# A change to a kernel

A Trainium2 kernel in Tile for eight cores. Each change is traced through the code before it is run; then its result is given, and at the end why.

## The inputs

From the reference program:

~~~python
D_MODEL = 1024
BATCH = 1
SEQ = 256
DEPTH = 2
N_HEADS = 16
HEAD_DIM = D_MODEL // N_HEADS
N_MIXERS = 2
DILATED_GROUPS = ((128, 1), (512, 4), (2048, 16))
N_DIL_GROUPS = len(DILATED_GROUPS)
N_KV_HEADS = 4
Q_PER_KV = N_HEADS // N_KV_HEADS
Q_BLOCK = 128
GRID_W = 64
ROPE_THETA = 10000.0
D_FF = (7 * D_MODEL) // 2
N_EXPERTS = 8
TOP_K = 2
N_MOD = 6
EPS = 1e-6
NEG_INF = -1e30
kernel_name = 'hybrid_dilated_axial_moe_encoder'
_drawn_inputs = setup_float32
def setup_float32(seed: int = 0) -> dict:
    key = jax.random.key(0)
    ks = jax.random.split(key, 18)
    f32 = jnp.float32
    D = D_MODEL
    def nrm(k, shape, fan_in):
        return jax.random.normal(k, shape, f32) * (fan_in ** -0.5)
    return {
        'x': jax.random.normal(ks[0], (BATCH, SEQ, D), f32),
        'c': jax.random.normal(ks[1], (BATCH, D), f32),
        'mod_w': nrm(ks[2], (DEPTH, D, N_MOD * D), D),
        'mod_b': 0.02 * jax.random.normal(ks[3], (DEPTH, N_MOD * D), f32),
        'norm_g': 1.0 + 0.02 * jax.random.normal(ks[4], (DEPTH, 4, D), f32),
        'l0_w_in': nrm(ks[5], (D, N_DIL_GROUPS * 3 * D), D),
        'l0_w_out': nrm(ks[6], (D, D), D),
        'l0_ffn_w_gate': nrm(ks[7], (D, D_FF), D),
        'l0_ffn_w_up': nrm(ks[8], (D, D_FF), D),
        'l0_ffn_w_down': nrm(ks[9], (D_FF, D), D_FF),
        'l1_w_in': nrm(ks[10], (D, D + 2 * N_KV_HEADS * HEAD_DIM), D),
        'l1_q_norm_g': 1.0 + 0.02 * jax.random.normal(ks[11], (HEAD_DIM,), f32),
        'l1_k_norm_g': 1.0 + 0.02 * jax.random.normal(ks[12], (HEAD_DIM,), f32),
        'l1_w_out': nrm(ks[13], (D, D), D),
        'l1_router_w': nrm(ks[14], (D, N_EXPERTS), D),
        'l1_exp_w_gate': nrm(ks[15], (N_EXPERTS, D, D_FF), D),
        'l1_exp_w_up': nrm(ks[16], (N_EXPERTS, D, D_FF), D),
        'l1_exp_w_down': nrm(ks[17], (N_EXPERTS, D_FF, D), D_FF),
    }
def setup_float32(seed=0):
    import zlib
    import numpy as np
    out = dict(_drawn_inputs(seed))
    spreads = {}
    factors = {'l1_q_norm_g': 3.654, 'l1_k_norm_g': 3.653}
    for name, (base, spread) in spreads.items():
        noise = np.random.default_rng([zlib.crc32(name.encode()), seed]).standard_normal(out[name].shape)
        drawn = base * np.exp(spread * noise) if base else spread * noise
        out[name] = __import__('jax').numpy.asarray(drawn.astype(out[name].dtype))
    for name, factor in factors.items():
        out[name] = (out[name] * factor).astype(out[name].dtype)
    return out
def setup_inputs():
    return {k: jnp.asarray(v).astype(jnp.bfloat16) for k, v in setup_float32(0).items()}
~~~

## The kernel

This version passes the check below. Parts that the changes do not touch are left out, as marked.

~~~python
import numpy as np
import concourse.bass as bass
from concourse import mybir
from concourse.dve_ops import TENSOR_MUL_SAT
F32, F16, BF = mybir.dt.float32, mybir.dt.float16, mybir.dt.bfloat16
AF = mybir.ActivationFunctionType
ALU = mybir.AluOpType
AX = mybir.AxisListType
RG = [list(range(8))]
D, T, DFF, FS = 1024, 256, 3584, 448
EPS = 1e-6
PERM = np.array([2 * (p % 128) + p // 128 for p in range(256)])
def input_shard_spec():
    ax = ("core_a", "core_b", "hbm")
    return {
        "l0_ffn_w_gate": (None, ax),
        "l0_ffn_w_up": (None, ax),
        "l0_ffn_w_down": (ax, None),
        "l1_exp_w_gate": (None, None, ax),
        "l1_exp_w_up": (None, None, ax),
        "l1_exp_w_down": (None, ax, None),
    }
def _tables():
# ... lines 24 to 27 left out
    for qt in range(2):
# ... lines 29 to 33 left out
        ):
            d = np.abs(q - k[None, :])
            ok = (d <= win) & (d % dil == 0)
            dist[qt, :, lo:lo + len(k)] = np.where(ok, d, 1e30)
    slopes = np.exp2(-8.0 * np.arange(1, 17) / 16).astype(np.float32)
    nsl = np.zeros((8, 128, 2), np.float32)
# ... lines 40 to 62 left out
def kernel(tc, ins, outs):
# ... lines 64 to 71 left out
    def act(**kw):
        i = nc.scalar.activation(**kw)
        if table["load"] is not None:
            tc.add_manual_dep(i.ins, table["load"].ins.name, order_dep, reason="table")
        table["last"] = i
        return i
    def use_table(name):
        i = nc.scalar.preload_act_table_set(name)
        if table["last"] is not None:
            tc.add_manual_dep(i.ins, table["last"].ins.name, order_dep, reason="table")
        table["load"] = i
    def after(i, j):
        tc.add_manual_dep(i.ins, j.ins.name, order_dep, reason="order")
        return i
    def gated(i, j):
        tc.add_manual_dep(i.ins, j.ins.name, sync_dep, reason="gate")
        return i
    wq, plan, depth = [], [], [4]
    def wdma(out, in_, gate=None):
        i = nc.sync.dma_start(out=out, in_=in_)
        if len(wq) >= depth[0]:
            tc.add_manual_dep(i.ins, wq[-depth[0]].ins.name, sync_dep, reason="pace")
        if gate is not None:
            tc.add_manual_dep(i.ins, gate.ins.name, sync_dep, reason="gate")
        wq.append(i)
        return i
    def emit(n, gate=None):
        while n and plan:
            n -= 1
            p = plan.pop(0)
            if callable(p):
                p = p()
                plan[0:0] = p[1:]
                p = p[0]
            wdma(*p, gate=gate)
# ... lines 107 to 114 left out
    ):
        def pa(shape, dt=F32):
            return psa.tile(shape, dt, name="pa", tag="pa")
        def pb(shape, dt=F32):
            return psb.tile(shape, dt, name="pb", tag="pb")
        def exchange(out, in_, pattern, gather):
            with tc.collective(replica_groups=RG, shared_outs=[out], sems=1) as cc:
                (recv,) = cc.sems
                kw = {"repeat": pattern} if gather else {"rearrange": pattern}
                inc = cc.remote_dma_broadcast_einops(out, in_, remote_sem=recv, **kw)
                cc.wait_inc(recv, inc, acquire=[out])
        use_table("natural_log_exp_and_others")
        rowsA = cst.tile([128, 128], BF, name="rowsA")
        rowsB = cst.tile([128, 128], BF, name="rowsB")
        ident = cst.tile([128, 128], F16, name="ident_s")
# ... lines 130 to 133 left out
        modw0 = wts.tile([128, 8, 256], BF, name="modw0", tag="w")
        wdma(modw0[:], ins["mod_w"][0].rearrange("(k p) n -> p k n", p=128)[:, :, bass.ds(pid * 256, 256)])
        early = wts.tile([128, 9216], BF, name="early", tag="w")
# ... lines 137 to 144 left out
        nsl = cst.tile([128, 2], F32, name="nsl_s")
        sel = cst.tile([128, 2, 32], BF, name="sel_s")
        win = wts.tile([128, 9, 8, 128], BF, name="win", tag="w")
        wv = ins["l0_w_in"].rearrange("(k p) n -> p k n", p=128)
        wdma(win[:, 0], wv[:, :, bass.ds(pid * 128, 128)])
        rem = cst.tile([128, 4, 1024], BF, name="rem")
        big = cst.tile([128, 6144], BF, name="big")
        onesb = cst.tile([128, 128], BF, name="onesb")
        nc.vector.memset(onesb[:], 1.0)
        blk1 = cst.tile([128, 128], BF, name="blk1")
        nc.vector.memset(blk1[:], 0.0)
        nc.vector.memset(blk1[0:64, 0:64], 1.0)
        nc.vector.memset(blk1[64:128, 64:128], 1.0)
        epst = cst.tile([128, 1], F32, name="epst")
        nc.vector.memset(epst[:], EPS)
        eps64 = cst.tile([128, 1], F32, name="eps64")
        nc.vector.memset(eps64[:], 64 * EPS)
        zero = cst.tile([128, 128], BF, name="zero")
        nc.gpsimd.memset(zero[:], 0.0)
        ones16 = cst.tile([128, 128], F16, name="ones16")
        nc.vector.memset(ones16[:], 1.0)
        identb = cst.tile([128, 128], BF, name="identb")
        nc.vector.tensor_copy(identb[:], ident[:])
        made = {}
        vA = cst.tile([128, 104], F32, name="vA")
        p = pa([128, 104])
        nc.tensor.matmul(p[:, 96:104], lhsT=rowsA[96:104, :], rhs=ident[96:104, 96:104], start=True, stop=True)
        cT = cst.tile([128, 8], F32, name="cT")
        nc.vector.tensor_copy(cT[:], p[:, 96:104])
        cact = cst.tile([128, 8], F16, name="cact")
        ex = wrk.tile([128, 8], F32, name="ex")
# ... lines 176 to 179 left out
        def modmm(w, nb, name):
            ps = pa([128, nb])
            for b in range(nb):
                for k in range(8):
                    made["mm"] = nc.tensor.matmul(ps[:, b:b + 1], lhsT=w[:, k, b * 128:(b + 1) * 128],
                                                  rhs=cact[:, k:k + 1], start=(k == 0), stop=(k == 7))
                    if "op" in made:
                        after(made["mm"], made["op"])
            loc = cst.tile([128, nb], F32, name=name + "l")
            made["m"] = nc.vector.tensor_copy(loc[:], ps[:])
            return loc[:]
        def modall(nb, name):
            return cst.tile([128, 8, nb], F32, name=name)
# ... lines 193 to 204 left out
        vB = cst.tile([128, 64], F32, name="vB")
# ... lines 206 to 209 left out
        cs = cst.tile([128, 2, 256], F16, name="cs_s")
        rot = cst.tile([128, 128], F16, name="rot_s")
        tri = cst.tile([128, 640], F16, name="tri_s")
        iota = tri[:, 128:640]
        rw = cst.tile([128, 8, 8], BF, name="rw")
        rowsC = cst.tile([2, 128], BF, name="rowsC")
        def addmb(src, nb, off, name):
            out = cst.tile([128, nb], F32, name=name)
            nc.vector.tensor_tensor(out=out[:], in0=src[:].rearrange("p r b -> p (r b)"), in1=vA[:, off:off + nb],
                                    op=ALU.add)
            return out
        def scale1(sc, g, name):
            out = cst.tile([128, 8], F32, name=name)
            made[name] = nc.vector.scalar_tensor_tensor(out=out[:], in0=sc, scalar=1.0, in1=g, op0=ALU.add, op1=ALU.mult)
            return out
        def prod(a, b, name):
            out = cst.tile([128, 8], F32, name=name)
            nc.vector.tensor_tensor(out=out[:], in0=a, in1=b, op=ALU.mult)
            return out
# ... lines 229 to 231 left out
        ps = pb([128, 512])
        for _ in range(6):
            after(nc.tensor.matmul(ps[:], lhsT=zero[:], rhs=modw0[:, 0:2].rearrange("p k n -> p (k n)"), start=True,
                                   stop=True), made["mm"])
        xT = cst.tile([128, 8, 32], F32, name="xT")
        diag = cst.tile([128, 2, 128], F16, name="diag")
        for q in range(2):
            junk = wrk.tile([128, 1024], BF, name="junk", tag="ms")
            ssq = wrk.tile([128, 1], F32, name="ssq")
            if q == 0:
                after(act(out=junk[:], in_=xb[:, q], func=AF.Square, accum_out=ssq[:]), made["ex"])
            else:
                after(nc.vector.tensor_tensor_reduce(out=junk[:], in0=xb[:, q], in1=xb[:, q], scale=1.0, scalar=0.0,
                                                     op0=ALU.mult, op1=ALU.add, accum_out=ssq[:]), made["m"])
            act(out=ssq[:], in_=ssq[:], func=AF.Ln, scale=1.0 / D, bias=epst[:])
# ... lines 247 to 268 left out
        tc.add_manual_dep(i.ins, made["A1"].ins.name, sync_dep, reason="after the first exchange")
        qk = cst.tile([128, 2, 3, 256], F16, name="qk")
# ... lines 271 to 280 left out
        W = {}
        def wo_rows(l):
            return ins[f"l{l}_w_out"][bass.ds(pid * 128, 128)]
        def plan_modw1():
            t = wts.tile([128, 5120], BF, name="modw1", tag="w")
            W["modw1"] = m = t[:, 0:4096].rearrange("p (k n) -> p k n", k=8)
            W["wo0"] = wo = t[:, 4096:5120]
            return [(m[:, 2 * j:2 * j + 2], mwv[0, :, 2 * j:2 * j + 2, bass.ds(pid * 512 + 2048, 512)])
                    for j in range(4)] + [(wo, wo_rows(0))]
        def plan_mid():
            t = wts.tile([128, 9216], BF, name="mid", tag="w")
            W["wo1"] = wo = t[:, 8192:9216]
            W["l1w"] = l1w = t[:, 0:2048].rearrange("p (k n) -> p k n", k=8)
            W["modw2"] = m = t[:, 2048:8192].rearrange("p (k n) -> p k n", k=8)
            l1v = ins["l1_w_in"].rearrange("(k p) n -> p k n", p=128)
            pid2 = nc.sync.snap(pid // 2)
            return [(m[:, 2 * j:2 * j + 2], mwv[1, :, 2 * j:2 * j + 2, bass.ds(pid * 768, 768)]) for j in range(4)] + [
                (l1w[:, :, 0:128], l1v[:, :, bass.ds(pid * 128, 128)]),
                (l1w[:, :, 128:192], l1v[:, :, bass.ds(pid2 * 64 + 1024, 64)]),
                (l1w[:, :, 192:256], l1v[:, :, bass.ds(pid2 * 64 + 1280, 64)]),
                (wo, wo_rows(1)),
            ]
        def plan_ffn(g, u, d, name, rems):
            def f():
                t = wts.tile([128, 10240], BF, name=name, tag="w")
# ... lines 306 to 310 left out
                    for k in range(0, 8, 2):
                        out.append((gu[:, k:k + 2, 448 * j:448 * j + 448],
                                    src.rearrange("(k p) f -> p k f", p=128)[:, k:k + 2]))
                for c in range(3):
                    out.append((dn[:, c], d[128 * c:128 * c + 128]))
                for dd, slot, half in rems:
                    out.append((rem[64 * half:64 * half + 64, slot], dd[384:448]))
                return out
            return f
        def plan_expert(e):
            dd = ins["l1_exp_w_down"]
            return plan_ffn(ins["l1_exp_w_gate"][e], ins["l1_exp_w_up"][e], dd[e], f"e{e}",
                            [(dd[e + i], e // 2, i) for i in range(2)] if e % 2 == 0 else [])
        def plan_moe():
            W["moe"] = wts.tile([128, 10240], BF, name="moe", tag="w")
            return plan_expert(5)()
        plan += [plan_modw1,
                 plan_ffn(ins["l0_ffn_w_gate"], ins["l0_ffn_w_up"], ins["l0_ffn_w_down"], "ffn0",
                          [(ins["l0_ffn_w_down"], 3, 0)]),
                 plan_mid] + [plan_expert(e) for e in range(5)] + [plan_moe, plan_expert(6), plan_expert(7)]
        emit(9)
        gated(nc.sync.dma_start(out=cs[:], in_=cs_d[:, :, :]), made["qk"])
        gated(nc.sync.dma_start(out=rot[:], in_=rot_d[:, :]), made["qk"])
        gated(nc.sync.dma_start(out=tri[:], in_=tri_d[:, :]), made["qk"])
        gated(nc.sync.dma_start(out=rw[:], in_=ins["l1_router_w"].rearrange("(k p) e -> p k e", p=128)), made["qk"])
        for j, nm in enumerate(("l1_q_norm_g", "l1_k_norm_g")):
            for hh in range(2):
                gated(nc.sync.dma_start(out=rowsC[j:j + 1, 64 * hh:64 * hh + 64],
                                        in_=ins[nm].rearrange("(o d) -> o d", o=1)), made["qk"])
        def expsum(src, neg, P, scale):
            den = wrk4.tile([128, 1], F32, name="den")
            act(out=P, in_=src, func=AF.Exp, scale=scale, bias=neg, accum_out=den[:])
            return den
        def pv(Ps, dens, O, vs):
            tps, pts = [], []
            for (q, h, hs, qs), P, den in zip(units, Ps, dens):
                n = len(vs(h, q))
                dg = wrk4.tile([128, 128], F16, name="dg")
                nc.vector.reciprocal(out=den[:], in_=den[:])
                made["dg"] = nc.vector.tensor_scalar(out=dg[:], in0=ident[:], scalar1=den[:], scalar2=None, op0=ALU.mult)
                tp = pa([128, n, 128])
                for i in range(n):
                    nc.tensor.matmul(tp[:, i], lhsT=P[:, i * 128:(i + 1) * 128], rhs=dg[:], start=True, stop=True)
                tps.append(tp)
                if len(tps) % 2:
                    continue
                for tp in tps[-2:]:
                    pt = wrk4.tile([128, n, 128], F16, name="pt")
                    if len(pts) % 2:
                        nc.scalar.copy(pt[:], tp[:])
                    else:
                        after(nc.vector.tensor_copy(pt[:], tp[:]), made["dg"])
                    pts.append(pt)
            for (q, h, hs, qs), pt in zip(units, pts):
                for i, v in enumerate(vs(h, q)):
                    made["pv"] = nc.tensor.matmul(O[hs, qs], lhsT=v, rhs=pt[:, i], start=(i == 0),
                                                  stop=(i == len(vs(h, q)) - 1), skip_group_check=True)
        units = [(q, h, slice(64 * h, 64 * h + 64), slice(128 * q, 128 * q + 128)) for q in range(2) for h in range(2)]
        Ss, Ps, dens = [], [], []
        for q, h, hs, qs in units:
            S = pa([128, 512])
            nc.tensor.matmul(S[:, 0:256], lhsT=qk[hs, 0, 0, qs], rhs=qk[hs, 1, 0, :], start=True, stop=True)
            for g in (1, 2):
                nc.tensor.matmul(S[:, 128 + 128 * g:256 + 128 * g], lhsT=qk[hs, 0, g, qs], rhs=qk[hs, 1, g, qs],
                                 start=True, stop=True)
            Ss.append(S)
        for (q, h, hs, qs), S in zip(units, Ss):
            ms = wrk.tile([128, 512], F32, name="ms", tag="ms")
            neg = wrk4.tile([128, 1], F32, name="neg")
            nc.vector.tensor_tensor_reduce(out=ms[:], in0=S[:], in1=bias[:, h, q], scale=-1.0, scalar=3.0e38,
                                           op0=ALU.add, op1=ALU.min, accum_out=neg[:])
            P = wrk4.tile([128, 512], F16, name="P")
            dens.append(expsum(ms[:], neg[:], P[:], -1.0))
            Ps.append(P)
        vt = cst.tile([128, 2, 3, 128], F16, name="vt")
# ... lines 386 to 393 left out
        O = pb([128, 256])
        hsl = lambda h: slice(64 * h, 64 * h + 64)
        pv(Ps, dens, O, lambda h, q: [vt[:, 0, 0, hsl(h)], vt[:, 1, 0, hsl(h)], vt[:, q, 1, hsl(h)], vt[:, q, 2, hsl(h)]])
        oT = cst.tile([128, 256], F16, name="oT0", tag="oT")
        made["oT"] = nc.vector.tensor_copy(oT[:], O[:])
        GG = [[None] * 2, [None] * 2]
        AA = [[None] * 2, [None] * 2]
        BB = [[None] * 2, [None] * 2]
        m2 = modall(4, "m2a")
        def mod0():
            mv = addmb(m2, 32, 16, "mv2")
            GG[0][0] = prod(mv[:, 0:8], ng(0, 1), "GG00")
            BB[0][1] = mv[:, 8:16]
            AA[0][1] = scale1(mv[:, 16:24], ng(0, 2), "AA01")
            GG[0][1] = prod(mv[:, 24:32], ng(0, 3), "GG01")
        def bck(v):
            return v.unsqueeze(2).broadcast_to([128, 8, 32])
        def bct(v):
            return v.unsqueeze(1).broadcast_to([128, 8, 32])
        def rstd(src, between=None):
            sq = wrk.tile([128, 8, 32], BF, name="sq")
            act(out=sq[:], in_=src, func=AF.Square)
            if between is not None:
                between()
            ss = pb([128, 32])
            for m in range(8):
                nc.tensor.matmul(ss[:], lhsT=onesb[:], rhs=sq[:, m], start=(m == 0), stop=(m == 7))
            rs = wrk.tile([128, 32], F32, name="rs")
            act(out=rs[:], in_=ss[:], func=AF.Ln, scale=1.0 / D, bias=epst[:])
            act(out=rs[:], in_=rs[:], func=AF.Exp, scale=-0.5)
            return rs
        def residual(yps, gg, out=None):
            t = wrk.tile([128, 8, 32], F32, name="rt", tag="rt")
            rs = rstd(yps, lambda: nc.vector.tensor_tensor(out=t[:], in0=yps, in1=bck(gg), op=ALU.mult))
            nc.vector.tensor_tensor(out=t[:], in0=t[:], in1=bct(rs[:]), op=ALU.mult)
            nc.vector.tensor_tensor(out=xT[:] if out is None else out, in0=xT[:], in1=t[:], op=ALU.add)
        def modulated(a, b, name):
            u = wrk.tile([128, 8, 32], F32, name="u", tag="u")
            nc.vector.tensor_tensor(out=u[:], in0=xT[:], in1=bck(a), op=ALU.mult)
            rs = rstd(xT[:])
            nc.vector.tensor_tensor(out=u[:], in0=u[:], in1=bct(rs[:]), op=ALU.mult)
            h = cst.tile([128, 8, 32], F16, name=name + "l")
            made["h"] = nc.vector.tensor_tensor(out=h[:], in0=u[:], in1=bck(b), op=ALU.add)
            return h
        Hv = big[:, 0:2048].bitcast(F16).rearrange("p (r k t) -> p r k t", r=8, k=8)
        def modulate_gather(a, b, name):
            h = modulated(a, b, name)
            exchange(Hv, h[:], "R p k t -> S p R k t", True)
            return Hv
        def reduce_scatter(make, halves=False, extra=None):
            yb = big[:, 2048:4096].bitcast(F16).rearrange("p (x s m t) -> p x s m t", x=2, s=8, m=4)
            yr = big[:, 4096:6144].bitcast(F16).rearrange("p (x r f) -> p x r f", x=2, r=8)
            with tc.collective(replica_groups=RG, shared_outs=[yr[:, 0], yr[:, 1]] + ([extra[0][:]] if extra else []),
                               sems=3) as cc:
                for x in range(2):
                    for i in range(2):
                        ps = make(2 * x + i)
                        for j in range(2):
                            src, dst = ps[:, j], yb[:, x, :, 2 * i + j, :]
                            if halves:
                                src = src.rearrange("p (h s t) -> p s h t", h=2, s=8)
                                dst = dst.rearrange("p s (h t) -> p s h t", h=2)
                            else:
                                src = src.rearrange("p (s t) -> p s t", s=8)
                            made["y"] = (nc.scalar.copy if j else nc.vector.tensor_copy)(dst, src)
                    inc = cc.remote_dma_broadcast_einops(yr[:, x], yb[:, x].rearrange("p s m t -> p s (m t)"),
                                                         remote_sem=cc.sems[x], rearrange="R p S f -> S p R f")
                if extra is not None:
                    cc.remote_dma_broadcast_einops(extra[0][:], extra[1](), remote_sem=cc.sems[2],
                                                   repeat="R p b -> S p R b")
                for x in range(2):
                    cc.wait_inc(cc.sems[x], inc, acquire=[yr[:, x]])
                if extra is not None:
                    cc.wait_inc(cc.sems[2], inc, acquire=[extra[0][:]])
            if extra is not None:
                extra[2]()
            y = pa([128, 8, 32])
            for x in range(2):
                for r in range(8):
                    nc.tensor.matmul(y[:, 4 * x:4 * x + 4].rearrange("p m t -> p (m t)"), lhsT=ident[:], rhs=yr[:, x, r],
                                     start=(r == 0), stop=(r == 7))
            return y
        def outproj(oT, wo, extra=None):
            def make(i):
                ps = pb([128, 2, 256])
                for j in range(2):
                    m = 2 * i + j
                    made["op"] = nc.tensor.matmul(ps[:, j], lhsT=wo[:, m * 128:(m + 1) * 128], rhs=oT[:], start=True,
                                                  stop=True)
                return ps
            return reduce_scatter(make, extra=extra)
        def warm(n):
            ps = pb([128, 512])
            for _ in range(n):
                nc.tensor.matmul(ps[:], lhsT=zero[:], rhs=iota.bitcast(BF), start=True, stop=True)
        y = outproj(oT, W["wo0"], (m2, lambda: modmm(W["modw1"], 4, "m2"), mod0))
        ps = pb([128, 8, 32])
        for k in range(8):
            for q in range(2):
                after(nc.tensor.matmul(ps[:, k], lhsT=xb[:, q, k * 128:(k + 1) * 128], rhs=sel[:, q],
                                       start=(q == 0), stop=(q == 1)), made["op"])
        nc.vector.tensor_copy(xT[:], ps[:])
        emit(8, made["y"])
        residual(y[:], GG[0][0][:])
        H = modulate_gather(AA[0][1][:], BB[0][1], "H0")
        emit(21, made["h"])
        warm(10)
        use_table("silu_and_others")
        def gate_up(gu, rhs, at, half, s, bank, pe=None, ac=None, ve=None, outer=False):
            pe = pe or (lambda a: a.rearrange("p (r t) -> p r t", r=8))
            ac = ac or (lambda a: a)
            ch = {}
            for i in range(4):
                b = bank(i)
                ch[2 * i], ch[2 * i + 1] = b[:, 0], b[:, 1]
            def chunks(*cs):
                for ks in ([(k, k + 1) for k in range(0, 8, 2)] if outer else [range(8)]):
                    for c in cs:
                        for k in ks:
                            nc.tensor.matmul(pe(ch[c]), lhsT=gu[:, k, c * 128:(c + 1) * 128], rhs=rhs(k),
                                             start=(k == 0 and (c % 2 == 0 or not outer)), stop=(k == 7),
                                             skip_group_check=outer)
            def silu(c):
                pn = 128 if c < 3 else 64
                act(out=ac(s[0:pn, c]), in_=ac(ch[c][0:pn]), func=AF.Silu)
            def mult(f0):
                c, lo = f0 // 128, f0 % 128
                u, ul = 3 + (f0 + 64) // 128, (f0 + 64) % 128
                ol = 64 * half if c == 3 else lo
                o, a, b = at[ol:ol + 64, c], s[lo:lo + 64, c], ch[u][ul:ul + 64]
                if ve is None:
                    nc.vector.tensor_tensor(out=o, in0=a, in1=b, op=ALU.mult)
                else:
                    nc.vector.custom_op(TENSOR_MUL_SAT, out=ve(o), in0=ve(a), in1=ve(b), s0=3.0e38, s1=-3.0e38)
# ... lines 528 to 547 left out
        vC = cst.tile([128, 2], F32, name="vC")
        p = pa([128, 2])
        nc.tensor.matmul(p[:], lhsT=rowsC[:, :], rhs=ident[0:2, 0:2], start=True, stop=True)
        nc.vector.tensor_copy(vC[:], p[:])
        cosg = cst.tile([128, 2, 256], F16, name="cosg")
        rotg = cst.tile([128, 2, 128], F16, name="rotg")
        for j in range(2):
            nc.gpsimd.tensor_scalar(out=cosg[:, j], in0=cs[:, 0], scalar1=vC[:, j:j + 1], scalar2=None, op0=ALU.mult)
            nc.gpsimd.tensor_scalar(out=rotg[:, j], in0=rot[:], scalar1=vC[:, j:j + 1], scalar2=None, op0=ALU.mult)
        sv = [cst.tile([128, 4, 256], BF, name="sv0")[:],
              qk[:].bitcast(BF).rearrange("p a g n -> p (a g n)")[:, 0:1024].rearrange("p (c n) -> p c n", c=4)]
        at = wrk.tile([128, 4, 256], BF, name="at", tag="ms")
        nc.gpsimd.memset(at[64:128, 3], 0.0)
        gu0, dn0 = W["ffn0"]
        gate_up(gu0, lambda k: H[:, :, k, :], at, 0, sv[0], lambda i: pa([128, 2, 256]))
        use_table("natural_log_exp_and_others")
        m3 = modall(6, "m3a")
        def mod1():
            mv = addmb(m3, 48, 48, "mv3")
            BB[1][0] = mv[:, 0:8]
            AA[1][0] = scale1(mv[:, 8:16], ng(1, 0), "AA10")
            GG[1][0] = prod(mv[:, 16:24], ng(1, 1), "GG10")
            BB[1][1] = mv[:, 24:32]
            AA[1][1] = scale1(mv[:, 32:40], ng(1, 2), "AA11")
            GG[1][1] = prod(mv[:, 40:48], ng(1, 3), "GG11")
        def ffn_down(i):
            ps = pb([128, 2, 256])
            for j in range(2):
                m = 2 * i + j
                for f in range(4):
                    w = dn0[:, f] if f < 3 else rem[:, 3]
                    nc.tensor.matmul(ps[:, j], lhsT=w[:, m * 128:(m + 1) * 128], rhs=at[:, f],
                                     start=(f == 0), stop=(f == 3))
            return ps
        y = reduce_scatter(ffn_down, extra=(m3, lambda: modmm(W["modw2"], 6, "m3"), mod1))
        emit(7, made["y"])
        residual(y[:], GG[0][1][:])
        H = modulate_gather(AA[1][0][:], BB[1][0], "H1")
        emit(20, made["h"])
        warm(9)
        qr = cst.tile([128, 256], F16, name="qr")
        k2 = cst.tile([128, 256], F16, name="k2")
        vT = cst.tile([128, 256], F16, name="vT")
        rsq = cst.tile([128, 2, 2], F32, name="rsq")
        for j in (1, 0):
            pn = 128 if j == 0 else 64
            ps = pa([128, 256])
            for k in range(8):
                nc.tensor.matmul(ps[:].rearrange("p (r t) -> p r t", r=8),
                                 lhsT=W["l1w"][:, k, 128 * j:128 * j + 128], rhs=H[:, :, k, :],
                                 start=(k == 0), stop=(k == 7))
            raw = wrk.tile([128, 256], F16, name="raw")
            nc.scalar.copy(raw[0:pn], ps[0:pn])
            sq = wrk.tile([128, 256], BF, name="sq1")
            act(out=sq[0:pn], in_=ps[0:pn], func=AF.Square)
            rq = pb([128, 256])
            nc.tensor.matmul(rq[0:pn], lhsT=rotg[0:pn, j, 0:pn], rhs=raw[0:pn], start=True, stop=True)
            if j:
                ss = pb([128, 256])
                nc.tensor.matmul(ss[0:pn], lhsT=blk1[0:pn, 0:pn], rhs=sq[0:pn], start=True, stop=True)
                rs = wrk.tile([128, 256], F32, name="rs1", tag="ms")
                act(out=rs[0:pn], in_=ss[0:pn], func=AF.Ln, scale=1.0 / 64, bias=epst[0:pn])
                act(out=rs[0:pn], in_=rs[0:pn], func=AF.Exp, scale=-0.5)
                nc.vector.tensor_copy(vT[64:128], ps[64:128])
            else:
                ss = pb([128, 2, 2])
                for q in range(2):
                    nc.tensor.matmul(ss[:, q], lhsT=sq[:, q * 128:(q + 1) * 128], rhs=blk1[:, 0:128:64], start=True,
                                     stop=True)
                act(out=rsq[:], in_=ss[:], func=AF.Ln, bias=eps64[:])
                act(out=rsq[:], in_=rsq[:], func=AF.Exp, scale=-0.5)
            t1 = wrk.tile([128, 256], F32, name="t1", tag="rt")
            nc.vector.tensor_tensor(out=t1[0:pn], in0=raw[0:pn], in1=cosg[0:pn, j], op=ALU.mult)
            t2 = wrk.tile([128, 256], F32, name="t2", tag="u")
            nc.vector.tensor_tensor(out=t2[0:pn], in0=rq[0:pn], in1=cs[0:pn, 1], op=ALU.mult)
            if j:
                nc.vector.tensor_tensor(out=t1[0:pn], in0=t1[0:pn], in1=t2[0:pn], op=ALU.add)
                nc.vector.tensor_tensor(out=k2[0:pn], in0=t1[0:pn], in1=rs[0:pn], op=ALU.mult)
                nc.scalar.copy(k2[64:128], k2[0:64])
            else:
                nc.vector.tensor_tensor(out=qr[:], in0=t1[:], in1=t2[:], op=ALU.add)
        Ss, Ps, dens, negs = [], [], [], []
        for q, h, hs, qs in units:
            S = pa([128, 256])
            nc.tensor.matmul(S[:], lhsT=qr[hs, qs], rhs=k2[hs, :], start=True, stop=True)
            Ss.append(S)
        for (q, h, hs, qs), S in zip(units, Ss):
            neg = wrk4.tile([128, 1], F32, name="neg")
            nc.vector.tensor_reduce(out=neg[:], in_=S[:], axis=AX.X, op=ALU.max, negate=True)
            nc.vector.tensor_tensor(out=neg[:], in0=neg[:], in1=rsq[:, q, h:h + 1], op=ALU.mult)
            P = wrk4.tile([128, 512], F16, name="P")
            dens.append(expsum(S[:], neg[:], P[:, 0:256], rsq[:, q, h:h + 1]))
            Ps.append(P)
        v1 = cst.tile([128, 2, 64], F16, name="v1")
        ps = pb([128, 2, 64], F16)
        for q in range(2):
            nc.tensor.transpose(ps[:, q], vT[64:128, q * 128:(q + 1) * 128], ident[64:128, 64:128])
        nc.scalar.copy(v1[:], ps[:])
        O = pb([128, 256])
        pv(Ps, dens, O, lambda h, q: [v1[:, 0], v1[:, 1]])
        oT = cst.tile([128, 256], F16, name="oT1", tag="oT")
        nc.vector.tensor_copy(oT[:], O[:])
        y = outproj(oT, W["wo1"])
        emit(10, made["y"])
        residual(y[:], GG[1][0][:])
        h2 = modulated(AA[1][1][:], BB[1][1], "H2")
        lg = pb([32, 8])
        for k in range(8):
            nc.tensor.matmul(lg[:], lhsT=h2[:, k], rhs=rw[:, k], start=(k == 0), stop=(k == 7))
        tr = pa([32, 1024], F16)
        for k in range(8):
            nc.tensor.transpose(tr[:, k * 128:(k + 1) * 128], h2[:, k], ident[:])
        pay = cst.tile([32, 32], F16, name="pay")
        top = wrk.tile([32, 8], F32, name="top")
        nc.vector.max(out=top[:], in_=lg[:])
        idx = wrk.tile([32, 8], mybir.dt.uint32, name="idx")
        nc.vector.max_index(out=idx[:], in_max=top[:], in_values=lg[:])
        neg = wrk.tile([32, 1], F32, name="neg2")
        nc.vector.tensor_scalar(out=neg[:], in0=top[:, 0:1], scalar1=-1.0, scalar2=None, op0=ALU.mult)
        el = wrk.tile([32, 8], F32, name="el")
        act(out=el[:], in_=lg[:], func=AF.Exp, bias=neg[:])
        own = cst.tile([32, 1024], BF, name="own", tag="rows")
        nc.scalar.copy(own[:, 0:512], tr[:, 0:512])
        g_ = nc.scalar.copy(own[:, 512:1024], tr[:, 512:1024])
        idf = wrk.tile([32, 2], F32, name="idf")
        nc.vector.tensor_scalar(out=idf[:], in0=idx[:, 0:2], scalar1=1.0, scalar2=None, op0=ALU.add)
        i8 = iota[0:32, 0:8]
        m1_ = wrk.tile([32, 8], F32, name="m1_")
        nc.vector.tensor_scalar(out=m1_[:], in0=i8, scalar1=idf[:, 0:1], scalar2=None, op0=ALU.is_equal)
        nc.vector.scalar_tensor_tensor(out=pay[:, 0:8], in0=i8, scalar=idf[:, 1:2], in1=m1_[:], op0=ALU.is_equal,
                                       op1=ALU.add)
        nc.vector.memset(pay[:, 8:9], 0.0)
        nc.vector.tensor_tensor_scan(out=pay[:, 9:17], data0=iota[0:32, 0:1].broadcast_to([32, 8]), data1=pay[:, 0:8],
                                     initial=0.0, op0=ALU.mult, op1=ALU.add)
        den = wrk.tile([32, 1], F32, name="den2")
        nc.vector.tensor_tensor_reduce(out=el[:], in0=el[:], in1=pay[:, 0:8], scale=1.0, scalar=0.0, op0=ALU.mult,
                                       op1=ALU.add, accum_out=den[:])
        nc.vector.reciprocal(out=den[:], in_=den[:])
        nc.vector.tensor_scalar(out=pay[:, 16:24], in0=el[:], scalar1=den[:], scalar2=None, op0=ALU.mult)
        depth[0] = 6
        emit(20, g_)
        mw = W["moe"]
        htok = mw[:, 0:2048].rearrange("p (h f) -> p h f", h=2)
        he = [mw[:, 2048 + 2048 * i:4096 + 2048 * i].rearrange("p (k n) -> p k n", k=8) for i in range(2)]
        av = [mw[:, 6144 + 1024 * i:7168 + 1024 * i].rearrange("p (c n) -> p c n", c=4) for i in range(2)]
        ohg = mw[:, 8192:9216].bitcast(F16).rearrange("p (h s) -> p h s", h=2)
        for i in range(2):
            nc.gpsimd.memset(av[i][64 - 64 * i:128 - 64 * i, 3], 0.0)
        route = cst.tile([128, 2, 24], F16, name="route")
        with tc.collective(replica_groups=RG, shared_outs=[htok, route[:]], sems=2) as cc:
            s0, s1 = cc.sems
            pat, sz = "R (h p) f -> S (R p) h f", {"h": 2, "p": 16}
            n1 = cc.remote_dma_broadcast_einops(route[:], pay[:, 0:24], remote_sem=s1, repeat=pat, sizes=sz)
            n0 = cc.remote_dma_broadcast_einops(htok, own[:], remote_sem=s0, repeat=pat, sizes=sz)
            cc.wait_inc(s1, n1, acquire=[route[:]])
            cc.wait_inc(s0, n0, acquire=[htok])
        use_table("silu_and_others")
        msk = route[:, :, 0:8]
        rp = pa([128, 4, 8])
        rank, cnt, off = rp[:, 0:2], rp[:, 2], rp[:, 3]
        nc.tensor.matmul(rp[:, 2:4].rearrange("p a e -> p (a e)"), lhsT=ones16[:], rhs=route[:, 0, 0:16], start=True,
                         stop=False)
        nc.tensor.matmul(rp[:, 2:4].rearrange("p a e -> p (a e)"), lhsT=ones16[:], rhs=route[:, 1, 0:16], start=False,
                         stop=True)
        nc.tensor.matmul(rank[:, 0], lhsT=tri[:, 0:128], rhs=route[:, 0, 0:8], start=True, stop=True)
        nc.tensor.matmul(rank[:, 1], lhsT=ones16[:], rhs=route[:, 0, 0:8], start=True, stop=False)
        nc.tensor.matmul(rank[:, 1], lhsT=tri[:, 0:128], rhs=route[:, 1, 0:8], start=False, stop=True)
        ints = cst.tile([1, 17], mybir.dt.int32, name="ints")
        nc.vector.tensor_scalar(out=ints[:, 16:17], in0=rp[0:1, 3, 7:8], scalar1=-256.0, scalar2=0.0, op0=ALU.add,
                                op1=ALU.max)
# ... lines 718 to 720 left out
        rm = cst.tile([128, 2, 8], F32, name="rm")
        nc.vector.tensor_tensor(out=rm[:], in0=rank, in1=msk, op=ALU.mult)
        def onehot(e):
            oh = wrk3.tile([128, 2, 256], BF, name="oh")
            for h in range(2):
                (nc.vector if e < 2 else nc.gpsimd).tensor_scalar(
                    out=oh[:, h], in0=iota[:, 0:256], scalar1=rm[:, h, e:e + 1], scalar2=None, op0=ALU.is_equal)
            return oh
        ohs = {0: onehot(0)}
        ET = mybir.EngineType
        engines = {ET.PE: nc.tensor, ET.DVE: nc.vector, ET.Activation: nc.scalar}
        why = "counts of 256 tokens and their sums"
        reg = {et: ({}, {}, {}) for et in engines}
        def load_counts(g):
            for et, eng in engines.items():
                _, v = nc.values_load_multi_w_load_instructions(
                    ints[0:1, 4 * g:4 * g + 4], engines={et}, min_val=1, max_val=256, skip_runtime_bounds_check_because=why)
                es = [4 * g + i for i in range(4)]
                r = [eng.shape_register(e) for e in es]
                eng.move_shape(r, [[(1, v[i])] for i in range(4)])
                reg[et][0].update(zip(es, r))
                if et != ET.PE:
                    r = [eng.shape_register(8 + e) for e in es]
                    eng.move_shape(r, [[(1, v[i]), (256, 2)] for i in range(4)])
                    reg[et][1].update(zip(es, r))
        def load_offsets(g):
            for et in (ET.DVE, ET.Activation):
                _, v = nc.values_load_multi_w_load_instructions(
                    ints[0:1, 8 + 4 * g:12 + 4 * g], engines={et}, min_val=0, max_val=512,
                    skip_runtime_bounds_check_because=why)
                reg[et][2].update({4 * g + i: v[i] for i in range(4)})
                if g == 1:
                    _, v = nc.values_load_multi_w_load_instructions(
                        ints[0:1, 16:17], engines={et}, min_val=0, max_val=256, skip_runtime_bounds_check_because=why)
                    reg[et][2][7] = v[0]
        load_counts(0)
        gate = route[:, :, 16:24]
        pos = wrk.tile([128, 2, 8], F32, name="pos")
        ofb = cst.tile([128, 8], F32, name="ofb")
        nc.vector.tensor_copy(ofb[:], off)
        nc.vector.tensor_tensor(out=pos[:], in0=rm[:], in1=ofb[:].unsqueeze(1).broadcast_to([128, 2, 8]), op=ALU.add)
        nc.vector.tensor_tensor(out=pos[:], in0=pos[:], in1=msk, op=ALU.mult)
        sab = cst.tile([128, 2, 2], F32, name="sab")
        gab = cst.tile([128, 2, 2], F32, name="gab")
# ... lines 765 to 767 left out
        sel8 = wrk.tile([128, 2, 8], F32, name="sel8")
        nc.vector.tensor_tensor(out=sel8[:], in0=pos[:], in1=sab[:, 0].unsqueeze(2).broadcast_to([128, 2, 8]),
                                op=ALU.is_equal)
        nc.vector.tensor_tensor(out=sel8[:], in0=sel8[:], in1=gate, op=ALU.mult)
# ... lines 772 to 774 left out
        def by(et, two=False):
            def f(e):
                return lambda a: a.shape_from_register(reg[et][1 if two else 0][e])
            return f
        PEn, ACn, VEn = by(ET.PE), by(ET.Activation), by(ET.DVE)
        AC2, VE2 = by(ET.Activation, True), by(ET.DVE, True)
        yp = [pb([128, 2, 256]) for _ in range(4)]
        gp = [pa([128, 2, 256]) for _ in range(4)]
        for ps in yp + gp[2:]:
            nc.tensor.matmul(ps[:].rearrange("p a n -> p (a n)"), lhsT=zero[:], rhs=tri[:, 128:640].bitcast(BF), start=True, stop=True)
        Yt = big[:].rearrange("p (m n) -> p m n", m=8)
        def gather(e):
            h = he[e % 2]
            for i in range(4):
                ps = gp[i]
                for j in range(2):
                    for q in range(2):
                        nc.tensor.matmul(PEn(e)(ps[:, j]), lhsT=htok[:, q, (2 * i + j) * 128:(2 * i + j + 1) * 128],
                                         rhs=PEn(e)(ohs[e][:, q]), start=(q == 0), stop=(q == 1))
                o = h[:, 2 * i:2 * i + 2]
                if i % 2:
                    act(out=AC2(e)(o), in_=AC2(e)(ps[:]), func=AF.Copy)
                else:
                    nc.vector.tensor_copy(VE2(e)(o), VE2(e)(ps[:]))
        def down(e, part=range(4), out=yp):
            dn = W[f"e{e}"][1]
            at = av[e % 2]
            for i in part:
                for j in range(2):
                    m = 2 * i + j
                    for f in range(4):
                        w = dn[:, f] if f < 3 else rem[:, e // 2]
                        nc.tensor.matmul(PEn(e)(out[i][:, j]), lhsT=w[:, m * 128:(m + 1) * 128], rhs=PEn(e)(at[:, f]),
                                         start=(f == 0), stop=(f == 3))
                et = ET.Activation if i % 2 else ET.DVE
                o = Yt[:, 2 * i:2 * i + 2] if e < 7 else Yt[:, 2 * i:2 * i + 2, 256:768]
                o = o[:, :, bass.ds(reg[et][2][e], 256)]
                (nc.scalar.copy if i % 2 else nc.vector.tensor_copy)(o, out[i][:])
        def spread(j, out):
            ps = out[:].rearrange("p a n -> p (a n)").bitcast(BF)
            for m in range(8):
                nc.tensor.transpose(ps[:, m * 128:(m + 1) * 128], Yt[:, m, j * 128:(j + 1) * 128], identb[:])
            nc.vector.tensor_copy(ysl[:, j, 0:512], ps[:, 0:512])
            nc.scalar.copy(ysl[:, j, 512:1024], ps[:, 512:1024])
        def combine(i, ts):
            for j in range(2):
                m = 2 * i + j
                for t in ts:
                    nc.tensor.matmul(yp[i][:, j], lhsT=ysl[:, t, m * 128:(m + 1) * 128], rhs=gt[:, t],
                                     start=(t == 0 and j == 0), stop=(t == 3), skip_group_check=True)
            return yp[i]
        gather(0)
        for e in range(8):
            if e in (2, 3):
                emit(64)
            if e < 7:
                ohs[e + 1] = onehot(e + 1)
            half = e % 2
            if e == 7:
                down(6)
                for j in range(4):
                    for h in range(2):
                        nc.tensor.matmul(gp[j // 2][:, j % 2, h * 128:(h + 1) * 128],
                                         lhsT=ohg[:, h, j * 128:(j + 1) * 128], rhs=ident[:], start=True, stop=True)
                    if j % 2:
                        (nc.scalar.copy if j == 3 else nc.vector.tensor_copy)(gt[:, j - 1:j + 1], gp[j // 2][:])
                for j in range(2):
                    spread(j, yp[j])
            gate_up(W[f"e{e}"][0], lambda k: PEn(e)(he[half][:, k]), av[half], half, sv[half], lambda i: gp[i][:], PEn(e),
                    ACn(e), VEn(e), outer=e == 7)
            if e == 0:
                load_offsets(0)
                load_counts(1)
            if e == 2:
                load_offsets(1)
            if 0 < e < 7:
                down(e - 1, (0, 1))
            if e < 7:
                gather(e + 1)
            if e == 2:
                for h in range(2):
                    nc.gpsimd.tensor_scalar(out=ohg[:, h], in0=iota, scalar1=sab[:, 0, h:h + 1],
                                            scalar2=gab[:, 0, h:h + 1], op0=ALU.is_equal, op1=ALU.mult)
                    t = wrk4.tile([128, 512], F16, name="P")
# ... lines 859 to 863 left out
            if e == 4:
                post = wts.tile([128, 10240], BF, name="post", tag="w")
                ysl = post[:, 0:4096].rearrange("p (j f) -> p j f", j=4)
                gt = post[:, 4096:5120].rearrange("p (j t) -> p j t", j=4)
        for i in range(2):
            combine(i, (0, 1))
# ... lines 870 to 876 left out
        xo = cst.tile([128, 8, 32], BF, name="xo")
        residual(y[:], GG[1][1][:], xo[:])
        rows = cst.tile([32, 1024], BF, name="rows", tag="rows")
        ov = outs[0][0].rearrange("(r t q) d -> q t r d", q=2, t=32)
        allx = [wts.tile([32, 8, 512], BF, name=f"allx{x}", tag="w") for x in range(2)]
# ... lines 882 to 897 left out
~~~

## The check

Each version is built for the chip and then run in the instruction-level simulator with its race detector on. The run must end, and the outputs must be finite and agree with the reference within bounds. A version can fail by a data race, a semaphore race, a deadlock, NaN or inf, wrong values, a read of memory that it has not written, or a refusal by the build. The simulator fills memory that was never written with NaN and refuses most reads of bytes that still belong to an earlier tile. Tile gives a tile its slot at its first write; tiles of one tag take their slots in the order in which the code first writes them, while other ready work may be reordered; a deadlock over slots is found when the kernel is built.

## Change 1, to the kernel above

~~~diff
--- before.py
+++ after.py
@@ -337,6 +337,11 @@
             for hh in range(2):
                 gated(nc.sync.dma_start(out=rowsC[j:j + 1, 64 * hh:64 * hh + 64],
                                         in_=ins[nm].rearrange("(o d) -> o d", o=1)), made["qk"])
+        def heat(ps, n, dep):
+            w = ps.shape[-1] // 128
+            for _ in range(n):
+                after(nc.tensor.matmul(ps.rearrange("p (a n) -> p a n", a=w), lhsT=zero[:],
+                                       rhs=onesb[:].unsqueeze(1).broadcast_to([128, w, 128]), start=True, stop=True), dep)
         def expsum(src, neg, P, scale):
             den = wrk4.tile([128, 1], F32, name="den")
             act(out=P, in_=src, func=AF.Exp, scale=scale, bias=neg, accum_out=den[:])
@@ -349,8 +354,10 @@
                 nc.vector.reciprocal(out=den[:], in_=den[:])
                 made["dg"] = nc.vector.tensor_scalar(out=dg[:], in0=ident[:], scalar1=den[:], scalar2=None, op0=ALU.mult)
                 tp = pa([128, n, 128])
+                if len(tps) in (1, 2, 3):
+                    heat(tp[:].rearrange("p a n -> p (a n)"), 1, made["tp"])
                 for i in range(n):
-                    nc.tensor.matmul(tp[:, i], lhsT=P[:, i * 128:(i + 1) * 128], rhs=dg[:], start=True, stop=True)
+                    made["tp"] = nc.tensor.matmul(tp[:, i], lhsT=P[:, i * 128:(i + 1) * 128], rhs=dg[:], start=True, stop=True)
                 tps.append(tp)
                 if len(tps) % 2:
                     continue
@@ -468,6 +475,7 @@
             if extra is not None:
                 extra[2]()
             y = pa([128, 8, 32])
+            heat(y[:].rearrange("p m t -> p (m t)"), 8, made["end"])
             for x in range(2):
                 for r in range(8):
                     nc.tensor.matmul(y[:, 4 * x:4 * x + 4].rearrange("p m t -> p (m t)"), lhsT=ident[:], rhs=yr[:, x, r],
@@ -476,10 +484,12 @@
         def outproj(oT, wo, extra=None):
             def make(i):
                 ps = pb([128, 2, 256])
+                if i == 0:
+                    heat(ps[:].rearrange("p a n -> p (a n)"), 2, made["pv"])
                 for j in range(2):
                     m = 2 * i + j
-                    made["op"] = nc.tensor.matmul(ps[:, j], lhsT=wo[:, m * 128:(m + 1) * 128], rhs=oT[:], start=True,
-                                                  stop=True)
+                    made["op"] = made["end"] = nc.tensor.matmul(ps[:, j], lhsT=wo[:, m * 128:(m + 1) * 128], rhs=oT[:],
+                                                                start=True, stop=True)
                 return ps
             return reduce_scatter(make, extra=extra)
         def warm(n):
@@ -493,7 +503,7 @@
                 after(nc.tensor.matmul(ps[:, k], lhsT=xb[:, q, k * 128:(k + 1) * 128], rhs=sel[:, q],
                                        start=(q == 0), stop=(q == 1)), made["op"])
         nc.vector.tensor_copy(xT[:], ps[:])
-        emit(8, made["y"])
+        emit(9, made["y"])
         residual(y[:], GG[0][0][:])
         H = modulate_gather(AA[0][1][:], BB[0][1], "H0")
         emit(21, made["h"])
@@ -576,8 +586,8 @@
                 m = 2 * i + j
                 for f in range(4):
                     w = dn0[:, f] if f < 3 else rem[:, 3]
-                    nc.tensor.matmul(ps[:, j], lhsT=w[:, m * 128:(m + 1) * 128], rhs=at[:, f],
-                                     start=(f == 0), stop=(f == 3))
+                    made["end"] = nc.tensor.matmul(ps[:, j], lhsT=w[:, m * 128:(m + 1) * 128], rhs=at[:, f],
+                                                   start=(f == 0), stop=(f == 3))
             return ps
         y = reduce_scatter(ffn_down, extra=(m3, lambda: modmm(W["modw2"], 6, "m3"), mod1))
         emit(7, made["y"])
@@ -601,7 +611,7 @@
             sq = wrk.tile([128, 256], BF, name="sq1")
             act(out=sq[0:pn], in_=ps[0:pn], func=AF.Square)
             rq = pb([128, 256])
-            nc.tensor.matmul(rq[0:pn], lhsT=rotg[0:pn, j, 0:pn], rhs=raw[0:pn], start=True, stop=True)
+            made["rq"] = nc.tensor.matmul(rq[0:pn], lhsT=rotg[0:pn, j, 0:pn], rhs=raw[0:pn], start=True, stop=True)
             if j:
                 ss = pb([128, 256])
                 nc.tensor.matmul(ss[0:pn], lhsT=blk1[0:pn, 0:pn], rhs=sq[0:pn], start=True, stop=True)
@@ -629,6 +639,8 @@
         Ss, Ps, dens, negs = [], [], [], []
         for q, h, hs, qs in units:
             S = pa([128, 256])
+            if q == 0 and h == 0:
+                heat(S[:], 4, made["rq"])
             nc.tensor.matmul(S[:], lhsT=qr[hs, qs], rhs=k2[hs, :], start=True, stop=True)
             Ss.append(S)
         for (q, h, hs, qs), S in zip(units, Ss):
@@ -648,7 +660,7 @@
         oT = cst.tile([128, 256], F16, name="oT1", tag="oT")
         nc.vector.tensor_copy(oT[:], O[:])
         y = outproj(oT, W["wo1"])
-        emit(10, made["y"])
+        emit(13, made["y"])
         residual(y[:], GG[1][0][:])
         h2 = modulated(AA[1][1][:], BB[1][1], "H2")
         lg = pb([32, 8])
@@ -820,7 +832,7 @@
             for j in range(2):
                 m = 2 * i + j
                 for t in ts:
-                    nc.tensor.matmul(yp[i][:, j], lhsT=ysl[:, t, m * 128:(m + 1) * 128], rhs=gt[:, t],
+                    made["end"] = nc.tensor.matmul(yp[i][:, j], lhsT=ysl[:, t, m * 128:(m + 1) * 128], rhs=gt[:, t],
                                      start=(t == 0 and j == 0), stop=(t == 3), skip_group_check=True)
             return yp[i]
         gather(0)
~~~

### Trace

1. The diff in order.
 - New `heat(ps, n, dep)`: n matmuls of `zero` against a broadcast of `onesb` into a PSUM tile, ordered after `dep`.
 - `pv`: one heat into the second to fourth `tp` (tag `pa`), and `made["tp"]`.
 - `reduce_scatter`: eight heats into `y` (`pa`).
 - `outproj`: two heats into the first `ps` (pool `psb`), and `made["end"]`.
 - `emit(8, ...)` becomes `emit(9, ...)`: one more weight DMA, tag `w`.
 - `ffn_down`: sets `made["end"]`.
 - `rq`: sets `made["rq"]`; four heats into the first `S` of layer 1.
 - `emit(10, ...)` becomes `emit(13, ...)`: three more DMAs, tag `w`.
 - `combine`: sets `made["end"]`.

2. Are heat's operands legal and written? `zero` is BF [128,128], set by `nc.gpsimd.memset(zero[:], 0.0)`; `onesb` is BF, set by `nc.vector.memset(onesb[:], 1.0)`. Both precede every call. Shapes: `tp` in layer 0 has n=4, so 512 columns and w=4; in layer 1 n=2, so 256 and w=2; `y` and `S` have 256, w=2; outproj's `ps` has 512, w=4. The moving operand is [128,w,128] with a step of 0 in a free dimension; dim 0 still steps partitions. At most 512 fp32 fit one bank. The product is 0, finite.

3. Does heat leave a value in the sums? The real groups that follow in these tiles open with `start=True` (`start=(r == 0)` for `y`), and the Trainium skill's PSUM page says the first matmul with that flag clears the bits of its bank and quadrants and overwrites. In `y`, x=0 accumulates r=0..7, then x=1 opens on columns 128:256; x=0's data stays. Heat comes first as an overlapping earlier write on the same engine. Closed.

4. Row tiles: heat in `S` uses 128 rows, and the real matmul `lhsT=qr[hs, qs]` with h=0 uses rows 0:64. The skill's collision concerns different row tiles of one tiling mode running together. Here the row groups overlap, so the two cannot occupy those rows independently, and matmuls start and complete in program order. No fault follows.

5. Are the names set before use? `made["tp"]` is read only with `len(tps)` 1 to 3, after trip 0 has set it. `made["pv"]` is set in `pv` before `outproj`. `made["end"]` is set by `outproj`, `ffn_down` and `combine` inside `make`; the last reduce_scatter call is left out, but `made["end"]` exists by then in any case. `made["rq"]` is set at j=1 and j=0. Each dependency points at an earlier PE matmul, so no cycle.

6. Does an earlier first write of `y` or `ps` block a PSUM slot? The order of first writes within `pa` and `pb` stays that of the code: modmm's `pa` tile precedes `y`. Holding a slot earlier cannot delay an earlier tile. Closed.

7. The emits: count the plan. modw1 gives 4+1=5. ffn0 gives 8 gate/up pieces (two sources, four k pairs; part of that loop is left out), 3 down, 1 remainder: 12. mid gives 4+3+1=8. Even experts give 8+3+2=13, odd ones 11. Running ends: modw1 5, ffn0 17, mid 25, e0 38, e1 49, e2 62, e3 73, e4 86, e5 97, e6 110, e7 121. The old totals 9, 17, 38 land exactly on the ends of ffn0 and e0, which supports the piece count.

8. Old totals: 9, 17, 38, 45, 65, 75, and 95 after `emit(20, g_)`. So e5 is at 9 of 11 pieces and e6 is untouched until `if e in (2, 3): emit(64)`. New totals: 9, 18, 39, 46, 66, 79, 99. At 99, e5 is complete and two pieces of e6 are issued inside `emit(20, g_)`.

9. What does that alter in tag `w`? Slots go by first write. `plan_moe` makes the `moe` tile by `W["moe"] = wts.tile(...)`, but its first write in code is `nc.gpsimd.memset(av[i][...], 0.0)`, after `emit(20, g_)`. Old order: modw0, early, win, modw1, ffn0, mid, e0, e1, e2, e3, e4, e5, moe, e6. New order: ..., e4, e5, e6, moe.

10. Which slots can be free before `moe` is written? modw0, early, win, modw1, ffn0 and mid have readers that finish without the experts (mid's last is `wo1` in the second outproj). At best six are released. e0 to e5 are read only by `gate_up` and `down`, whose operands come from `he` and `av`, inside `moe`, filled from `htok`, also inside `moe`. So none of e0 to e5 can be released before `moe` has a slot.
 Old: e0..e5 plus moe need 7 slots. New: e0..e6 plus moe need 8.

11. Are there 8 slots? The `bufs` of `wts` is in the left-out lines 107 to 114, so space decides. A slot is 10240 BF elements, 20480 bytes; eight take 163840. The SBUF page gives about 208 KiB usable, leaving about 49,000 bytes. Printed `cst` tiles, single copies:
 - rem 8192 and big 12288: 20480.
 - rowsA, rowsB, ident, onesb, blk1, zero, ones16, identb, at 256: 2048, sum 22528.
 - sel 128, vA 416, vB 256: 23328.
 - cs 1024, rot 256, tri 1280, rw 128, rowsC 256: 26272.
 - xT 1024, diag 512, qk 3072: 30880.
 - vt 1536, oT 512, cosg 1024, rotg 512, sv0 2048: 36512.
 - qr, k2, vT 1536, own 2048, v1 256: 40352.
 - three `h` tiles 1536, xo 512: 42400.

 Working pools, even at one buffer each: ms 2048, rt 1024, u 1024, sq, raw and sq1 1536, P, pt and oh 3072, dg 256: 8960, sum 51360. That already exceeds about 49,000. Further buffers of `wrk4` and `wrk3` come on top. Eight slots do not fit. The passing order needs seven, so there are exactly seven.

12. Follow the failure. e6's first DMA needs the thirteenth slot grant: six releases free it, so e6 takes the last slot. `moe` then waits for a seventh release, which must be one of e0 to e6. e0's release waits for gate_up(0), that for gather(0), that for `htok`, and `htok` is in `moe`. The cycle holds on every schedule, since first writes of a tag follow the code and no other tile of the tag is releasable. The remaining e6 pieces come from `emit(64)` at e==2, so e6 cannot be released either.

13. Weighing: the heat matmuls close as zero writes overwritten by later starts. The four extra pieces push e6 ahead of `moe` in a seven-slot tag, and a cycle over slots results, found while the kernel is built. The forecast is a deadlock.

Verdict before the run: it deadlocks (chance of passing: 6 in 100).

### Result

The version deadlocked.

~~~text
concourse.bass_interp.DeadlockException: Deadlock detected!
Tile moe_1309 (needed by I-1328, InstRemoteDMABroadcastHostgenTriggerAnt from kernel.py::709) is waiting for a slot of tag 'w' of pool 'wts' (bufs=7); all of that tag's slots are held by e0_681, e1_695, e2_984, e3_998, e4_1217, e5_1310, e6_1322.
If the tiles on a line above must be live at the same time, raise bufs= for their tag or give some of them another tag.
Core 0, ins I-1330, InstRemoteDMABroadcastHostgenTriggerAnt from kernel.py::712 deadlocked waiting for instruction I-1328, InstRemoteDMABroadcastHostgenTriggerAnt from kernel.py::709 to complete in instruction I-1330
Core 0, ins I-1331, InstRemoteDMABroadcastHostgenTriggerAnt from kernel.py::713 deadlocked waiting for instruction I-1328, InstRemoteDMABroadcastHostgenTriggerAnt from kernel.py::709 to complete in instruction I-1331
Core 0, ins I-1331, InstRemoteDMABroadcastHostgenTriggerAnt from kernel.py::713 deadlocked waiting for instruction I-1330, InstRemoteDMABroadcastHostgenTriggerAnt from kernel.py::712 to start in instruction I-1331
Core 0, ins I-1332, InstRemoteWaitInc from kernel.py::714 deadlocked waiting for instruction I-1330, InstRemoteDMABroadcastHostgenTriggerAnt from kernel.py::712 to complete in instruction I-1332
Core 0, ins I-1332, InstRemoteWaitInc from kernel.py::714 deadlocked waiting for instruction I-1328, InstRemoteDMABroadcastHostgenTriggerAnt from kernel.py::709 to start in instruction I-1332
Core 0, ins I-1332, InstRemoteWaitInc from kernel.py::714 deadlocked waiting for instruction I-1331, InstRemoteDMABroadcastHostgenTriggerAnt from kernel.py::713 to start in instruction I-1332
Core 0, ins I-1333, InstRemoteWaitInc from kernel.py::715 deadlocked waiting for instruction I-1331, InstRemoteDMABroadcastHostgenTriggerAnt from kernel.py::713 to complete in instruction I-1333
[cut]
~~~

## Trying a fix

Steps 9 to 12 found this: `moe_1309`, needed by I-1328, waits while `e0_681` to `e6_1322` hold all seven slots of `w`. A repair must start `e6` after `moe`; shortening `emit(20, g_)` by four pieces offsets the larger emits and keeps them.

~~~diff
--- before.py
+++ after.py
@@ -698,5 +698,5 @@
         nc.vector.tensor_scalar(out=pay[:, 16:24], in0=el[:], scalar1=den[:], scalar2=None, op0=ALU.mult)
         depth[0] = 6
-        emit(20, g_)
+        emit(16, g_)
         mw = W["moe"]
         htok = mw[:, 0:2048].rearrange("p (h f) -> p h f", h=2)
~~~

The totals become 79 and then 95, so e5 stands at 9 of 11 pieces and e6 starts only in the `emit(64)` at e == 2, after `moe` is written. Tag `w` regains the slot order of the passing kernel, and the remaining 26 pieces are still issued. The earlier single pieces of mid and e1 need only slots whose readers are finished. The new risk is a fault in the heat matmuls that the deadlock hid; their zero writes precede the real starts, so it weighs little. Chance of passing: 88 in 100.

The patched version passed the check.

The run confirms that the patched version ends without a deadlock and with right values; it was not run on a chip. The patch cures the fault for the check. It gives up four pieces of prefetch at this emit: the last two of `e5` and first two of `e6` move to `emit(64)`. Of the forecast's single pieces, mid's needs no released slot: "need only slots whose readers are finished" fits e1's alone. The piece counts rest partly on left-out lines.

## Why change 1 failed

The rule is that of the check: tiles of one tag are first written in code order, and an expert's slot comes back only after matmuls that read `he` and `av`, views of `moe`. With seven slots, `moe` has to come before e6. In the first kernel the total of 95 pieces before `moe`, against e5's end at 97, protected these lines.

On a chip. The build stops while the instructions are being ordered, so no program exists and nothing reaches a chip.

The trace in hindsight. The forecast was right. Steps 8 to 10 decided it and hold. One clause of step 7 is false: of the old totals 9, 17 and 38, only 17 and 38 land on the end of a tile's pieces, and 9 falls inside ffn0 (pieces 6 to 17). The piece counts do not rest on it.

Step 7 counts ffn pieces partly from left-out lines and says so. Step 11 infers seven slots, since `bufs` was not printed, and the message confirms `bufs=7`. Step 9 names the `av` memset as the first write of `moe` in code; the message names a later instruction of the collective as the waiter, and either stands after e6's first pieces. The doubts over heat in steps 2 to 6 are settled for the simulator: the patched version keeps those calls and passes.

To carry over. When a change enlarges a prefetch count that pops tiles of one tag from a plan, total the pieces up to each later first write in that tag, and check that the tiles written before it leave it a slot when they cannot be released until it has been written. An extra tile ahead of it does harm only when it takes the last such slot.
